# A change to a kernel

A Trainium2 kernel in raw Bass. Each change is traced through the code before it is run; then its result is given, and at the end why.

## The inputs

From the reference program:

~~~python
D_MODEL = 1024
BATCH = 1
SEQ = 512
DEPTH = 1
CHUNK = 64
D_MIX = D_MODEL
HEAD_DIM = 64
ATT_WIDTH = 3 * D_MIX // 8
ATT_HEADS = ATT_WIDTH // HEAD_DIM
ATT_PAST_CHUNKS = 8
ATT_BAND = (ATT_PAST_CHUNKS + 1) * CHUNK
REL_CLIP = 128
ML_WIDTH = 3 * D_MIX // 8
ML_HEADS = ML_WIDTH // HEAD_DIM
CONV_WIDTH = 4
GLA_WIDTH = D_MIX - ATT_WIDTH - ML_WIDTH
GLA_HEADS = 4
GLA_DV = GLA_WIDTH // GLA_HEADS
GLA_DK = GLA_DV // 2
GLA_KW = GLA_HEADS * GLA_DK
GLA_RANK = 16
GLA_TAU = 16.0
IN_SPLITS = (ATT_WIDTH, ATT_WIDTH, ATT_WIDTH, ATT_WIDTH,
             ML_WIDTH, ML_WIDTH, ML_WIDTH, ML_WIDTH, ML_HEADS, ML_HEADS, ML_WIDTH,
             GLA_KW, GLA_KW, GLA_WIDTH, GLA_RANK, GLA_WIDTH)
D_IN = sum(IN_SPLITS)
EPS = 1e-6
NEG = -1e30
DEPTH_2 = 2
MEM_LEN = 256
N_MIXERS = 3
N_MIX_HEADS = 12
MIX_WIDTH = N_MIX_HEADS * HEAD_DIM
N_MEM_HEADS = 4
MEM_WIDTH = N_MEM_HEADS * HEAD_DIM
OUT_WIDTH = MIX_WIDTH + MEM_WIDTH
Q_BLOCK = 128
MLA_Q_RANK = 256
MLA_KV_RANK = 128
def setup_inputs(seed=0):
    out = dict(first_inputs(seed))
    for name, value in second_inputs(seed + 1).items():
        if name != "x":
            out[name + "_2"] = value
    return out
def setup_inputs(seed=0):
    import zlib
    import numpy as np
    out = dict(_drawn_inputs(seed))
    spreads = {}
    factors = {'b_alpha': 3.353,
     'rel_bias': 8.0,
     'mem_norm_2': 8.0,
     'mem_q_gain_2': 8.0,
     'mem_k_gain_2': 8.0,
     'fox_q_gain_2': 3.997,
     'fox_k_gain_2': 4.813,
     'mla_qa_norm_2': 8.0,
     'mla_kva_norm_2': 5.508,
     'mla_q_gain_2': 8.0,
     'mla_k_gain_2': 8.0,
     'ffn_conv_b_2': 5.606}
    for name, (base, spread) in spreads.items():
        noise = np.random.default_rng([zlib.crc32(name.encode()), seed]).standard_normal(out[name].shape)
        drawn = base * np.exp(spread * noise) if base else spread * noise
        out[name] = jnp.asarray(drawn.astype(out[name].dtype))
    for name, factor in factors.items():
        out[name] = (out[name] * factor).astype(out[name].dtype)
    return out
~~~

## The kernel

This version passes the check below. Parts that the changes do not touch are left out, as marked.

~~~python
import itertools
from contextlib import ExitStack, contextmanager
import numpy as np
import concourse.bass as bass
from concourse import mybir
F32 = mybir.dt.float32
F32R = mybir.dt.float32r
BF16 = mybir.dt.bfloat16
I32 = mybir.dt.int32
ALU = mybir.AluOpType
ACT = mybir.ActivationFunctionType
AX = mybir.AxisListType.X
MUL, ADD, SUB, MAX, MIN = ALU.mult, ALU.add, ALU.subtract, ALU.max, ALU.min
P = 128
T = 512
# ... lines 16 to 78 left out
class Signal:
    def __init__(self, K, sem):
        self.K, self.sem, self.n = K, sem, 0
    def up(self, *names, frees=(), by=1):
        self.n += by
        for name in names:
            assert self.K.counting or self.K.value[name] == (self, self.n), name
            self.K.value[name] = (self, self.n)
        for name in frees:
            self.K.freed.setdefault(name, {})[id(self)] = (self, self.n)
        return self.sem, by
    def last(self):
        return self, self.n
class Waits:
    def __init__(self, e, K):
        self.e, self.K, self.seen = e, K, {}
    def wait_ge(self, signal, value):
        if value > self.seen.get(id(signal), 0):
            self.seen[id(signal)] = value
            self.e.wait_ge(signal.sem, value)
class Ring:
    def __init__(self, K, buffers, place=None):
        self.K, self.buffers, self.place, self.n = K, buffers, {} if place is None else place, 0
        K.rings.append(self)
# ... lines 103 to 106 left out
    def go_on_at(self, i):
        self.n = i
    def take(self, q, name):
        b = self.buffers[self.n % len(self.buffers)]
        self.n += 1
        self.place[name] = b
        return b.take(q, name)
    def __getitem__(self, name):
        return self.place.get(name, self.buffers[0]).t
class Buffer:
    def __init__(self, K, t, after=()):
        self.K, self.t, self.after, self.holder = K, t, after, None
    def take(self, q, name):
        if self.holder is not None:
            for signal, value in self.K.freed.get(self.holder, {}).values():
                q.wait_ge(signal, value)
            assert self.K.counting or self.holder in self.K.freed, (self.holder, name)
        else:
            for event in self.after:
                q.wait_ge(*self.K.at(event))
        self.holder = name
        return self.t
class Counted:
    def then_inc(self, sem, by):
        return self
class Counting:
    ins = Counted()
    def wait_ge(self, sem, value):
        pass
# ... lines 136 to 140 left out
class Kernel:
    def at(self, name):
        if self.counting:
            return self.value.get(name, (self.pe, 0))
        return self.value[name]
    def bank(self, name):
        return self.in_bank.get(name, self.RA.buffers[0]).t
# ... lines 148 to 150 left out
    def chunk(self, q, *key):
        i = self.nchunk
        self.nchunk += 1
        if self.counting:
            self.order.append(key)
            self.first_step.append(self.step)
        assert self.order[i] == key
        q.wait_ge(*self.at(("wlo", i)))
        kt, n = CHUNKS[key][3], CHUNKS[key][5]
        hi, lo = (w[i % 3][:, 0:kt * n].rearrange("p (k n) -> p k n", k=kt) for w in (self.whi, self.wlo))
        return i, hi, lo
    def used(self, i):
        if self.counting:
            self.last_step[i] = self.step
        return "wused", i
# ... lines 166 to 208 left out
def mm3(e, o, lh, ll, rh, rl, start, stop):
    e.matmul(o, lh, rh, start=start, stop=False)
    e.matmul(o, lh, rl, start=False, stop=False)
    return e.matmul(o, ll, rh, start=False, stop=stop)
class Parts:
    def __init__(self, gen, hi, lo, base=0):
        self.gen, self.hi, self.lo, self.base = gen, hi, lo, base
def pe_fm(e, q, K, key, x, kt, n, ring=None, rows=P, name=None):
    i, hi, lo = K.chunk(q, *key)
    o = (ring or K.RA).take(q, name or key)[0:rows, 0:n]
    for k in range(kt):
        q.wait_ge(*K.at((x.gen, "hi", k)))
        q.wait_ge(*K.at((x.gen, "lo", k)))
        z = mm3(e, o, hi[:, k, :], lo[:, k, :], x.hi[:, k, 0:n], x.lo[:, k, 0:n], k == 0, k == kt - 1)
    z.then_inc(*K.pe.up(name or key, K.used(i)))
def pe_pair(e, q, K, keys, x, kt, n, ring=None):
# ... lines 225 to 227 left out
        for key, (i, hi, lo), o in zip(keys, two, outs):
# ... lines 229 to 235 left out
def pe_tm(e, q, K, key, g, x, tiles, cols, mid=None):
    outs = []
    i, hi, lo = K.chunk(q, key, g, 0)
    for c in range(tiles):
        outs.append(K.RA.take(q, (key, g, "c", c))[:, 0:cols])
        for k in range(4):
            q.wait_ge(*K.at((x.gen, "hi", k)))
            q.wait_ge(*K.at((x.gen, "lo", k)))
            z = mm3(e, outs[c], x.hi[:, k, c * P:(c + 1) * P], x.lo[:, k, c * P:(c + 1) * P],
                    hi[:, k, :], lo[:, k, :], k == 0, False)
    z.then_inc(*K.pe.up(K.used(i)))
    if mid:
        mid()
    yield
    i, hi, lo = K.chunk(q, key, g, 1)
    for c in range(tiles):
        for k in range(4):
            q.wait_ge(*K.at((x.gen, "hi", k + 4)))
            q.wait_ge(*K.at((x.gen, "lo", k + 4)))
            z = mm3(e, outs[c], x.hi[:, k + 4, c * P:(c + 1) * P], x.lo[:, k + 4, c * P:(c + 1) * P],
                    hi[:, k, :], lo[:, k, :], False, k == 3)
        z.then_inc(*K.pe.up((key, g, "c", c), *([K.used(i)] if c == tiles - 1 else [])))
        yield
def pe_tiles(e, q, K, key, g, x, tiles, cols, extra=None):
    two = [K.chunk(q, key, g, half) for half in range(2)]
    for c in range(tiles):
        b = K.RP.take(q, (key, g, "c", c))
        for k in range(8):
            i, hi, lo = two[k // 4]
            q.wait_ge(*K.at((x.gen, "hi", k)))
            q.wait_ge(*K.at((x.gen, "lo", k)))
            z = mm3(e, b[:, 0:cols], x.hi[:, k, c * P:(c + 1) * P], x.lo[:, k, c * P:(c + 1) * P],
                    hi[:, k % 4, :], lo[:, k % 4, :], k == 0, k == 7)
        z.then_inc(*K.pe.up((key, g, "c", c), *([K.used(i) for i, hi, lo in two] if c == tiles - 1 else [])))
        if extra:
            extra(c)
        yield
def pe_turn(e, q, K, name, src, tiles, ring=None):
# ... lines 274 to 277 left out
def act_hi(e, q, K, name, bank, hi, scale=None):
# ... lines 279 to 284 left out
def dve_lo(e, q, K, name, bank, made, lo, hi, scale=None):
# ... lines 286 to 292 left out
def act_rstd(e, q, K, name, o, i, n, frees=()):
# ... lines 294 to 305 left out
    q.wait_ge(*K.at((name, "sq", tiles - 1, 1)))
# ... lines 307 to 316 left out
    def mset(name, ap, v, after=None):
# ... lines 318 to 344 left out
    e.tensor_copy(K.onesr[:], K.ones[:]).then_inc(*K.dve.up("onesr"))
# ... lines 346 to 584 left out
def dve_den(e, q, K):
# ... lines 586 to 589 left out
    def conv(m):
        b = K.bank(("mqk", m))
        t = K.tmp["cv", m]
        for s in range(1, 4):
            q.wait_ge(*K.at(("cv", m, s - 1)))
            e.scalar_tensor_tensor(out=t[:, s:T], in0=b[:, 0:T - s], scalar=K.col("conv_w", 4 * m + 3 - s), in1=t[:, s:T],
                                   op0=MUL, op1=ADD).then_inc(*K.dve.up(("cv", m, s), frees=[("mqk", m)] * (s == 3)))
# ... lines 597 to 621 left out
    for c in range(4):
# ... lines 623 to 628 left out
        if c == 1:
            dve_log_sigmoid(e, q, K, "fr", K.fr, 6)
            e.tensor_tensor_scan(K.Fsum, ones6, K.fr, 0.0, MUL, ADD).then_inc(*K.dve.up("Fsum"))
# ... lines 632 to 634 left out
        if c == 2:
# ... lines 636 to 638 left out
            e.tensor_tensor(K.em, K.Fsum, K.Am, ADD).then_inc(*K.dve.up("FA"))
# ... lines 640 to 646 left out
    e.tensor_tensor_scan(K.bT[:], K.ones[:, 0:1].to_broadcast([P, T]), al, 0.0, MUL, ADD).then_inc(
# ... lines 648 to 667 left out
    for c in range(4):
# ... lines 669 to 671 left out
        e.tensor_tensor(t, t, K.G[:, c, :], ADD).then_inc(*K.dve.up(("mg", "both", c)))
# ... lines 673 to 699 left out
def pool_den(e, q, K):
# ... lines 701 to 704 left out
    q.wait_ge(*K.pool.last())
    e.memset(K.U[0:64, :, 0:64], NEG).then_inc(*K.pool.up("U"))
    q.wait_ge(*K.pool.last())
    e.memset(K.mva[:, :, :, 64:65], 1.0).then_inc(*K.pool.up("mva1"))
    yield from steps(26)
    for c in range(4):
        q.wait_ge(*K.at("gains1"))
        q.wait_ge(*K.at(("G0", c)))
        q.wait_ge(*K.pool.last())
# ... lines 714 to 716 left out
    for c in range(4):
# ... lines 718 to 720 left out
        q.wait_ge(*K.pool.last())
        e.tensor_tensor(y, y, K.tmp["agt", c][:, 0:384], MUL).then_inc(*K.pool.up(("ya", c), frees=[("agt", c)]))
        yield
    for c in range(4):
        q.wait_ge(*K.at(("gg", "silu", c)))
        q.wait_ge(*K.pool.last())
        e.tensor_tensor(K.gg[:, c, :], K.gg[:, c, :], K.ggn[:], MUL).then_inc(*K.pool.up(("gg", c)))
        yield
def pool_masks(e, q, K):
    q.wait_ge(*K.at(("att", "fin", 2)))
    q.wait_ge(*K.pool.last())
    for i, b in enumerate(K.kl.buffers + K.ql.buffers):
        q.wait_ge(*K.pool.last())
        e.memset(b.t[:], 0.0).then_inc(*K.pool.up("levels0" if i == 3 else ("levels0", i)))
    q.wait_ge(*K.pool.last())
    e.memset(K.msk[:], 0.0).then_inc(*K.pool.up("msk0"))
    for li in range(3, 7):
# ... lines 738 to 740 left out
        q.wait_ge(*K.pool.last())
# ... lines 742 to 749 left out
def sp_again(e, q, K):
    x = K.d["x"].rearrange("a (c p) n -> p (a c) n", p=P)
    mem = K.d["mem_2"].rearrange("a (c p) n -> p (a c) n", p=P)
# ... lines 753 to 759 left out
    q.wait_ge(*K.at(("gl", "O", 3)))
    for c in range(2):
        e.dma_start(K.memt[:, c, :], mem[:, c, :]).then_inc(*K.mem_in[c].up(("mem_in", c), by=16))
    yield
class Head:
    def __init__(self, q, k, v, width, ready, v_ready, causal=False, bias=None, prep=None, low=None, add=None,
                 paired=False):
# ... lines 767 to 773 stand in the diff
        self.items = []
# ... lines 775 to 798 stand in the diff
        at = [(t, A.items[t][1], A.heads[A.items[t][0]], A.n(t), A.S.take(q, (A.name, "S", t))) for t in ts]
        z = {}
        for t, i, H, n, b in at:
            for r in H.ready:
                q.wait_ge(*K.at(r))
# ... lines 804 to 816 left out
        for t, i, H, n, b in at:
            z[t].then_inc(*K.pe.up((A.name, "S", t), frees=H.prep(None) if H.prep and i == 3 else ()))
# ... lines 819 to 821 left out
        q.wait_ge(*K.at((A.name, "P", t)))
        for j in range(n // P):
            z = e.transpose(b[:, j * P:(j + 1) * P], A.P[A.name, "P", t][:, j * P:(j + 1) * P], K.ident[:])
        z.then_inc(*K.pe.up((A.name, "T", t), frees=[(A.name, "P", t)]))
# ... lines 826 to 835 stand in the diff
                q.wait_ge(*K.at(r))
            z = e.matmul(o, A.pt[A.name, "pt", t][:, j * P:(j + 1) * P], A.heads[h].v(j), start=j == 0, stop=j == n // P - 1)
        z.then_inc(*K.pe.up((A.name, "pv", t), frees=[(A.name, "pt", t)]))
    for t in A.steps:
        if A.prep(t):
            for which in ("q", "k"):
                name, src, nz = A.prep(t)(which)
# ... lines 843 to 848 left out
        if 0 <= t < N and A.scored(t):
            score(A.scored(t))
        if 3 <= t <= N + 2:
# ... lines 852 to 862 left out
def act_att(e, q, K, A):
    N = len(A.items)
    def soft(t):
# ... lines 866 to 868 left out
        q.wait_ge(*K.at((A.name, "mx", t)))
        src = A.st[A.name, "s", t] if A.heads[h].bias else K.bank((A.name, "S", t))
        e.activation(p[:, 0:n], src[:, 0:n], ACT.Exp, bias=A.mx[:, h, i:i + 1], accum_out=A.rs[:, h, i:i + 1]).then_inc(
# ... lines 872 to 892 left out
def dve_att(e, q, K, A):
    N = len(A.items)
    def soft(t):
        h, i = A.items[t]
        n, m = A.n(t), A.mx[:, h, i:i + 1]
        if A.heads[h].bias:
            s = A.st.take(q, (A.name, "s", t))
            q.wait_ge(*K.at("U"))
            q.wait_ge(*K.at((A.name, "S", t)))
            e.tensor_tensor_reduce(s[:, 0:n], K.bank((A.name, "S", t))[:, 0:n], A.heads[h].bias(n), 1.0, -3e38, ADD, MAX,
                                   m).then_inc(*K.dve.up((A.name, "mx0", t), frees=[(A.name, "S", t)]))
            q.wait_ge(*K.at((A.name, "mx0", t)))
            e.tensor_scalar(m, m, -1.0, None, MUL).then_inc(*K.dve.up((A.name, "mx", t)))
        else:
            q.wait_ge(*K.at((A.name, "S", t)))
            e.tensor_reduce(m, K.bank((A.name, "S", t))[:, 0:n], AX, MAX, negate=True).then_inc(*K.dve.up((A.name, "mx", t)))
# ... lines 909 to 915 stand in the diff
        q.wait_ge(*K.at((A.name, "rr", p)))
        for i in range(4):
            ov = b[:, :].rearrange("p (h i n) -> p h i n", h=2, i=4)[:, :, i, :]
            e.tensor_tensor(A.out(p, i), ov, rr[:, :, i:i + 1].to_broadcast([P, 2, 64]), MUL).then_inc(
                *K.dve.up((A.name, "fin", p) if i == 3 else (A.name, "fin", p, i), frees=[(A.name, "O", p)] * (i == 3)))
    for t in A.steps:
        if A.prep(t):
            for which in ("q", "k"):
                name, scale, r = A.prep(t)(which + "h")
                hi, lo = K.mring[which][name]
                q.wait_ge(*K.at((name, "hi")))
                e.scalar_tensor_tensor(out=lo[:], in0=K.bank((name, "T"))[0:96, :], scalar=scale, in1=hi[:].bitcast(F32),
                                       op0=MUL, op1=SUB).then_inc(*K.dve.up((name, "lo"), frees=[(name, "T")]))
        if 1 <= t <= N:
            soft(t - 1)
        if A.st is None and 3 <= t <= N + 2:
# ... lines 932 to 939 stand in the diff
            dve_lo(e, q, K, (A.gen, "lo", kt), (A.name, "yT", p), (A.gen, "hi", kt), K.hlo[:, kt, :], K.hhi[:, kt, :])
        yield
def att_heads(K):
    def head(h):
# ... lines 944 to 971 left out
def pe_ml(e, q, K):
    for u in range(ML_STEPS):
# ... lines 974 to 979 left out
        at = [(h, J, K.RS1.take(q, ("ml", "S", h, J))) for h, J in ml_pair(u)]
# ... lines 981 to 986 left out
        if 4 <= u < 16:
# ... lines 988 to 998 left out
            if u % 2 == 1:
                z.then_inc(*K.pe.up(("ml", "O", h), frees=[("ml", "s", h)]))
        yield
def act_ml(e, q, K):
    for u in range(ML_STEPS):
# ... lines 1004 to 1012 left out
        for h in range(6):
            if u == ml_out(h):
                q.wait_ge(*K.at(("ml", "O", h)))
# ... lines 1016 to 1026 left out
def dve_ml(e, q, K):
    for u in range(ML_STEPS):
# ... lines 1029 to 1038 left out
        for h in range(6):
# ... lines 1040 to 1050 left out
            if u == ml_out(h) + 1:
                q.wait_ge(*K.at(("ml", "q", h)))
                e.tensor_reduce(K.small[:, 32 + 4 * h:36 + 4 * h],
                                K.tmp["ml", "q", h][:, 0:256].rearrange("p (i n) -> p i n", i=4),
                                AX, ADD).then_inc(*K.dve.up(("ml", "qsum", h), frees=[("ml", "q", h)]))
# ... lines 1056 to 1065 left out
def pool_ml(e, q, K):
    for u in range(ML_STEPS):
        for h, J in ml_pair(u):
            d = K.dts["ml", "d", h, J][:, 0:P]
            q.wait_ge(*K.at(("ml", "dexp", h, J)))
            q.wait_ge(*K.pool.last())
# ... lines 1072 to 1207 left out
def dve_gla(e, q, K):
# ... lines 1209 to 1230 left out
    def last(i):
# ... lines 1232 to 1302 left out
def act_wo1(e, q, K):
    def square(which, gi, c):
# ... lines 1305 to 1308 left out
        e.activation(t[:, 0:n], K.xt[:, c, g0:g0 + n], ACT.Square,
                     accum_out=K.sqs[:, c, "vw".index(which), gi:gi + 1]).then_inc(
# ... lines 1311 to 1314 left out
    for n, (gi, c) in enumerate(ITEMS):
# ... lines 1316 to 1318 left out
        if gi == 0 and c == 2:
            act_token_squares(e, q, K, "mem", K.memt, 2, 160, "mem_in")
            q.wait_ge(*K.at(("mem", "sum")))
# ... lines 1322 to 1332 left out
    q.wait_ge(*K.at(("wo1", "sums")))
    act_rstd(e, q, K, ("wo1", "r"), K.small[:, 136:140], K.small[:, 128:136:2], D)
    q.wait_ge(*K.at(("wo1", "sums2")))
# ... lines 1336 to 1341 left out
    for i in range(2):
        t = K.tmp.take(q, ("mksq", i))
        q.wait_ge(*K.at(("memk", i)))
        e.activation(t[:, 0:256], K.bank(("memk", i))[:, 0:256], ACT.Square).then_inc(*K.act.up(("mk", "sq", i)))
# ... lines 1346 to 1348 left out
def dve_wo1(e, q, K):
    def gained(gi, c):
# ... lines 1351 to 1353 left out
        q.wait_ge(*K.at(("wo1", "v", gi, c, "sum")))
        e.tensor_tensor(w, w, K.fgr[:, g0:g0 + n], MUL).then_inc(*K.dve.up(("wo1", "w", gi, c)))
# ... lines 1356 to 1358 left out
    for n, (gi, c) in enumerate(ITEMS):
        g0, w = GROUPS[gi]
        q.wait_ge(*K.at(("wo1", gi, "c", c)))
        q.wait_ge(*K.at("x2_in"))
        e.tensor_tensor(K.xt[:, c, g0:g0 + w], K.bank(("wo1", gi, "c", c))[:, 0:w], K.xt[:, c, g0:g0 + w], ADD).then_inc(
# ... lines 1364 to 1383 left out
    r, rs = K.small[:, 136:140], K.small[:, 140:144]
    q.wait_ge(*K.at(("wo1", "w", 2, 3, "sum")))
    e.tensor_reduce(K.small[:, 128:136].rearrange("p (c v) -> p c v", c=4), K.sqs, AX, ADD).then_inc(*K.dve.up(("wo1", "sums")))
    q.wait_ge(*K.at(("wo1", "r")))
    e.tensor_tensor(rs, K.small[:, 129:136:2], r, MUL).then_inc(*K.dve.up(("wo1", "sums1")))
    q.wait_ge(*K.at(("wo1", "sums1")))
    e.tensor_tensor(rs, rs, r, MUL).then_inc(*K.dve.up(("wo1", "sums2")))
    q.wait_ge(*K.at(("wo1", "s")))
    e.tensor_tensor(rs, rs, r, MUL).then_inc(*K.dve.up(("wo1", "rs")))
    yield
    q.wait_ge(*K.at(("wo1", "rs")))
    q.wait_ge(*K.at(("wo1", 2, "c", 3)))
# ... lines 1396 to 1399 left out
    for i in range(2):
        q.wait_ge(*K.at(("mk", "sq", i)))
# ... lines 1402 to 1406 left out
def pool_wo1(e, q, K):
    q.wait_ge(*K.pool.last())
    e.memset(K.sqs, 0.0).then_inc(*K.pool.up("sqs0"))
    yield
def act_square(e, q, K, s, k, parts=None):
    t = K.tmp.take(q, ("sq", s, k))
    q.wait_ge(*K.at(("x", s, k)))
    e.activation(t[:], K.xT[:, k, :], ACT.Square).then_inc(*K.act.up(("sq", s, k)))
    if parts is not None and k < 7:
        act_part(e, q, K, parts, ("sq", s, k))
# ... lines 1417 to 1420 left out
def pool_part(e, q, K, parts, name):
    hi, lo = parts[name, "parts"]
    q.wait_ge(*K.at((name, "hi")))
    q.wait_ge(*K.pool.last())
    e.tensor_tensor(lo[:], K.tmp[name][:], hi[:].bitcast(F32), SUB).then_inc(*K.pool.up((name, "lo"), frees=[name]))
def pe_sum_parts(e, q, K, parts, name, o, w, start, stop, made):
    hi, lo = parts[name, "parts"]
    q.wait_ge(*K.at((name, "lo")))
    e.matmul(o, w[:], hi[:], start=start, stop=False)
    e.matmul(o, w[:], lo[:], start=False, stop=stop).then_inc(*K.pe.up(made, frees=[(name, "parts")]))
def pe_sum_whole(e, q, K, s, k):
    q.wait_ge(*K.at("ones"))
    q.wait_ge(*K.at(("sq", s, k)))
    e.matmul(K.bank(("stat", s))[:], K.ones[:], K.tmp["sq", s, k][:], start=k == 0, stop=k == 7).then_inc(
# ... lines 1435 to 1438 left out
def act_norm(e, q, K, s, gen):
    rb = K.hold.take(q, ("rb", s))
    q.wait_ge(*K.at(("sum", s, 7)))
    act_rstd(e, q, K, ("rb", s), rb[:], K.bank(("stat", s))[:], D, frees=[("stat", s)])
    for k in range(8):
        q.wait_ge(*K.at((gen, "n", k)))
        e.copy(K.hhi[:, k, :], K.tmpd[gen, k][:]).then_inc(*K.act.up((gen, "hi", k)))
    yield
def dve_norm(e, q, K, s, gen, gname, g0):
    for k in range(8):
        t = K.tmpd.take(q, (gen, k))
        q.wait_ge(*K.at(("rb", s)))
        e.scalar_tensor_tensor(out=t[:], in0=K.xT[:, k, :], scalar=K.col(gname, g0 + k), in1=K.hold["rb", s][:], op0=MUL,
                               op1=MUL).then_inc(*K.dve.up((gen, "n", k), frees=[("rb", s)] * (k == 7)))
        if k % 2 == 0:
            q.wait_ge(*K.at((gen, "hi", k)))
# ... lines 1455 to 1457 left out
def pool_norm(e, q, K, gen):
    for k in range(1, 8, 2):
        q.wait_ge(*K.at((gen, "hi", k)))
        q.wait_ge(*K.pool.last())
        e.tensor_tensor(K.hlo[:, k, :], K.tmpd[gen, k][:], K.hhi[:, k, :].bitcast(F32), SUB).then_inc(
# ... lines 1463 to 1471 left out
def pe_fox(e, q, K):
    x = Parts("h2", K.hhi, K.hlo)
    def sums(j):
        o = K.RA.take(q, ("fs", j))
        q.wait_ge(*K.at("blkr"))
        pe_sum_parts(e, q, K, K.sq0, ("fsq", j), o[:], K.blkr, True, True, ("fs", j))
    pe_fm(e, q, K, ("ff", 0), x, 8, T)
    b = K.RA.take(q, "mksum")
    q.wait_ge(*K.at("blk"))
    for i in range(2):
        q.wait_ge(*K.at(("mk", "sq", i)))
# ... lines 1483 to 1485 left out
    pe_fm(e, q, K, ("fm", 0), x, 8, T)
    yield
    for j in range(1, 14):
        pe_fm(e, q, K, FOX_JOBS[j], x, 8, T)
        sums(j - 1)
        if j < 9:
            q.wait_ge(*K.at(("x1", 3)))
# ... lines 1493 to 1499 stand in the diff
        q.wait_ge(*K.at(FOX_JOBS[j]))
        e.activation(t[:], K.bank(FOX_JOBS[j])[:], ACT.Square).then_inc(*K.act.up(("fsq", j)))
        act_part(e, q, K, K.sq0, ("fsq", j))
    def norm(j):
# ... lines 1504 to 1506 left out
        hi, lo, g = fox_out(K, j)
        if lo is not None:
# ... lines 1509 to 1535 left out
def dve_fox(e, q, K):
    def norm(j):
        hi, lo, g = fox_out(K, j)
# ... lines 1539 to 1559 left out
    e.tensor_tensor_scan(K.cum[:], K.ones[0:12, 0:1].to_broadcast([12, T]), K.fpre[:], 0.0, MUL, ADD).then_inc(*K.dve.up("cum"))
# ... lines 1561 to 1592 left out
def pool_fox(e, q, K):
    def low(j):
        hi, lo, g = fox_out(K, j)
        if lo is not None:
            q.wait_ge(*K.at(("fh", j)))
            q.wait_ge(*K.pool.last())
            e.tensor_tensor(lo, K.tmp["fr", j][:], hi.bitcast(F32), SUB).then_inc(*K.pool.up(("fl", j), frees=[("fr", j)]))
    yield
    q.wait_ge(*K.pool.last())
# ... lines 1602 to 1616 left out
def fox_heads(K):
    def head(h):
        hf, m = half(h), h // 2
        return Head(lambda i: K.fqh[hf, m, i * P:(i + 1) * P], lambda n: K.fkh[hf, m, 0:n],
                    lambda j: K.fv[:, j, h * 64:(h + 1) * 64], lambda i: P * (i + 1),
                    [("fh", 2 + m), ("fl", 2 + m), ("fh", 8 + m), ("fl", 8 + m), ("cb", 64), "selb"],
                    lambda j: [("fv", j, h // 6)], True,
# ... lines 1624 to 1653 stand in the diff
    up, down, (ahi, alo, cr) = f"up{l}", f"down{l}", K.ff[l]
    pe_pair(e, q, K, [(up, 0), (up, 22)], x, 8, T)
    yield
    for hv in range(2):
        for ct in range(11):
            ch = 11 * hv + ct
            if ch:
                pe_fm(e, q, K, (up, ch), x, 8, T)
            yield
            if ch:
                pe_fm(e, q, K, (up, 22 + ch), x, 8, T)
            yield
        yield
        if hv == 1 and l == 0:
            K.STAT.take(q, ("stat", 2))
        for m in range(8):
# ... lines 1670 to 1675 left out
            z.then_inc(*K.pe.up((down, hv, m), K.used(i)))
# ... lines 1677 to 1688 left out
    up, down, (ahi, alo, cr) = f"up{l}", f"down{l}", K.ff[l]
# ... lines 1690 to 1736 left out
def dve_ffn(e, q, K, l):
    up, down, (ahi, alo, cr) = f"up{l}", f"down{l}", K.ff[l]
    def conv(key, ch):
        b, t = K.bank(key), cr[key, "cr"]
        for s in (1, 2):
            q.wait_ge(*K.at((key, f"c{s - 1}")))
            e.scalar_tensor_tensor(out=t[:, s:T], in0=b[:, 0:T - s], scalar=K.col(f"cw{l}", 3 * ch + 2 - s), in1=t[:, s:T],
                                   op0=MUL, op1=ADD).then_inc(*K.dve.up((key, f"c{s}"), frees=[key] * (s == 2)))
# ... lines 1745 to 1749 left out
    for hv in range(2):
# ... lines 1751 to 1759 left out
        for m in range(8):
            q.wait_ge(*K.at((down, hv, m)))
            done = (("x", "half", l, m), ("x", 2, m) if l == 0 else ("x", "out", m))[hv]
            if hv:
                q.wait_ge(*K.at(("x", "half", l, m)))
            e.tensor_tensor(K.xT[:, m, :], K.bank((down, hv, m))[:], K.xT[:, m, :], ADD).then_inc(
# ... lines 1766 to 1772 left out
def pool_ffn(e, q, K, l):
    up, down, (ahi, alo, cr) = f"up{l}", f"down{l}", K.ff[l]
    def mult(ch):
# ... lines 1776 to 1778 left out
        q.wait_ge(*K.pool.last())
        e.tensor_tensor(g[:], g[:], v[:], MUL).then_inc(*K.pool.up(("gated", l, ch), frees=[((up, 22 + ch), "cr")]))
    def low(hv, ct):
        g = cr[(up, 11 * hv + ct), "cr"]
        q.wait_ge(*K.at(("ahi", l, hv, ct)))
        q.wait_ge(*K.pool.last())
# ... lines 1785 to 1825 left out
def pool_rope(e, q, K):
    inv = np.float32(10000.0) ** (-np.arange(0, 32, 2, dtype=np.float32) / np.float32(32))
    for j in range(16):
        q.wait_ge(*K.pool.last())
        e.memset(K.ivf[:, j:j + 1], float(np.float32(inv[j]))).then_inc(*K.pool.up("ivf" if j == 15 else ("ivf", j)))
def dve_rope(e, q, K):
# ... lines 1832 to 1835 left out
    def done(name):
        return K.dve.up(("rope", name))
# ... lines 1838 to 1867 left out
def pe_lat(e, q, K):
    x = Parts("h3", K.hhi, K.hlo)
    def sums(name, j, start, stop, take):
        if take:
            K.RO.take(q, name)
        q.wait_ge(*K.at(("lsq", j)))
        z = e.matmul(K.bank(name)[:], K.ones[:], K.tmp["lsq", j][:], start=start, stop=stop)
        z.then_inc(*K.pe.up(name if stop else (name, j), frees=[("lsq", j)]))
# ... lines 1876 to 1936 left out
def dve_lat(e, q, K):
# ... lines 1938 to 1968 left out
    e.tensor_tensor(x2, t4[2], t4[3], ADD).then_inc(*K.dve.up("krr"))
# ... lines 1970 to 1977 left out
def pe_group(e, q, K, j, ring, last_norm=False):
    hi, lo = K.lhi, K.llo
    for c in range(4):
# ... lines 1981 to 1987 left out
        z.then_inc(*K.pe.up(("gq", j, c), *([K.used(i)] if c == 3 else [])))
# ... lines 1989 to 1991 left out
    for c in range(4):
# ... lines 1993 to 1996 left out
        mm3(e, b[:], hi[:, 2, c * P:(c + 1) * P], lo[:, 2, c * P:(c + 1) * P], wh[:, 0, :], wl[:, 0, :], True,
            True).then_inc(*K.pe.up(("gkv", j, c), *([K.used(i)] if c == 3 else [])))
# ... lines 1999 to 2001 left out
def act_group(e, q, K, j, last_norm=False):
# ... lines 2003 to 2006 left out
    def square(name, x, c):
        t = K.tmp.take(q, (name, j, c, "sq"))
        e.activation(t[:, 0:384], x[:, c].rearrange("p h n -> p (h n)"), ACT.Square).then_inc(*K.act.up((name, j, c, "sq")))
    def rstd(name, r):
        q.wait_ge(*K.at((name, j, 3, "sum")))
# ... lines 2012 to 2050 left out
def dve_group(e, q, K, j, last_norm=False):
# ... lines 2052 to 2056 left out
    def sums(name, r, c):
        q.wait_ge(*K.at((name, j, c, "sq")))
        e.tensor_reduce(r[:, 4 * c:4 * c + 4], K.tmp[name, j, c, "sq"][:, 0:384].rearrange("p (h n) -> p h n", h=4), AX,
                        ADD).then_inc(*K.dve.up((name, j, c, "sum"), frees=[(name, j, c, "sq")]))
# ... lines 2061 to 2078 left out
def pool_group(e, q, K, j, last_norm=False):
# ... lines 2080 to 2087 left out
    def scale(name, x, r):
        s = x[:].rearrange("p c h n -> p (c h) n")
        q.wait_ge(*K.at((name, j, "r")))
        q.wait_ge(*K.pool.last())
        e.tensor_tensor(s, s, r.unsqueeze(2).to_broadcast([P, 16, 96]), MUL).then_inc(*K.pool.up((name, j, "normed")))
    q.wait_ge(*K.at("krr"))
    q.wait_ge(*K.pool.last())
# ... lines 2095 to 2101 left out
    q.wait_ge(*K.pool.last())
    e.tensor_tensor(r4[0], x1, cb, MUL).then_inc(*K.pool.up(("turn", j, 0)))
    q.wait_ge(*K.pool.last())
    e.tensor_tensor(r4[1], x2, sb, MUL).then_inc(*K.pool.up(("turn", j, 1)))
    yield
    q.wait_ge(*K.pool.last())
    e.tensor_tensor(r4[2], x1, sb, MUL).then_inc(*K.pool.up(("turn", j, 2)))
    q.wait_ge(*K.pool.last())
# ... lines 2110 to 2112 left out
    q.wait_ge(*K.pool.last())
    e.tensor_tensor(x1, r4[0], r4[1], SUB).then_inc(*K.pool.up(("turn", j, 4)))
    q.wait_ge(*K.pool.last())
    e.tensor_tensor(x2, r4[2], r4[3], ADD).then_inc(*K.pool.up(("qrope", j)))
# ... lines 2117 to 2125 left out
def mla_heads(K):
    def head(h):
        j = h // 4
        def prep(which):
# ... lines 2130 to 2138 left out
        return Head(lambda i: part("q", 0)[:, i * P:(i + 1) * P], lambda n: part("k", 0)[:, 0:n],
                    lambda s: K.vts[j][:, s, h % 4, :], lambda i: P * (i + 1),
                    [(("mq", h), "lo"), (("mk", h), "lo")], lambda s: [("vz", j, 3)], True, prep=prep,
                    low=lambda i, n: (part("q", 1)[:, i * P:(i + 1) * P], part("k", 1)[:, 0:n]))
    return [head(h) for h in range(12)]
def weave(*parts):
    at = [((i + 0.5) / n, k, name) for k, (name, n) in enumerate(parts) for i in range(n)]
    return [name for _, _, name in sorted(at)]
def schedule():
    out = ["init"] + ["x"] * 2 + ["den"] * 4 + ["den", "att", "att"] * 17
    ml = weave(("ml", 18), ("den", 14))
# ... lines 2150 to 2157 stand in the diff
        for s in range(n):
# ... lines 2159 to 2167 stand in the diff
DENSE = list(itertools.accumulate(range(len(SCHEDULE)), lambda last, g: last if SCHEDULE[g] in CORES else g))
def run(e, q, K, signal, stages, ahead=None, behind=None):
    begun = {}
    for g, name in enumerate(SCHEDULE):
        K.step = g
        if name[0:3] == "bar":
            if signal:
                K.value[name, id(signal)] = (signal, signal.n)
            if signal is not K.pe:
# ... lines 2177 to 2191 left out
    K.nchunk = 0
# ... lines 2193 to 2203 left out
    K.nhi = 0
# ... lines 2205 to 2216 left out
    K.nlo = 0
# ... lines 2218 to 2241 left out
    K.nload = 0
# ... lines 2243 to 2248 left out
def memory(nc, K, ctx):
    def sb(name, shape, dt=F32, scope=ctx):
        return scope.enter_context(nc.sbuf_tensor(name, shape, dt))
# ... lines 2252 to 2263 left out
    K.in_bank = {}
    K.RA, K.STAT = Ring(K, banks[0:7], K.in_bank), Ring(K, banks[7:8], K.in_bank)
    K.RS, K.RT, K.RO = (Ring(K, b, K.in_bank) for b in (banks[0:4], banks[4:6], banks[6:8]))
    K.RS1, K.RT1, K.RO1 = (Ring(K, b, K.in_bank) for b in (banks[0:3], banks[3:5], banks[5:6]))
    K.RS2, K.RT2, K.RO2, K.RO0 = (Ring(K, b, K.in_bank) for b in (banks[0:2], banks[2:4], banks[4:6], banks[4:5]))
    K.RG, K.RP = (Ring(K, b, K.in_bank) for b in (banks[0:6], banks[6:8]))
    K.ident, K.identb, K.maskb = sb("ident", [P, P]), sb("identb", [P, P], BF16), sb("maskb", [P, P], BF16)
    K.zerob = sb("zerob", [P, P], BF16)
    K.ones, K.blk = sb("ones", [P, P]), sb("blk", [P, P])
    K.onesr, K.blkr = sb("onesr", [P, P], F32R), sb("blkr", [P, P], F32R)
    K.epsc, K.vc, K.small = sb("epsc", [P, 1]), sb("vc", [P, NVEC]), sb("small", [P, 256])
    K.sqs = K.small[:, 96:128].rearrange("p (c v g) -> p c v g", c=4, v=2)
    K.fb, K.sinT, K.cosT = sb("fb", [12, 1]), sb("sinT", [P, 4, 16]), sb("cosT", [P, 4, 16])
    K.gs, K.selb, K.gs1, K.gq96 = sb("gs", [P, 4]), sb("selb", [P, 12], BF16), sb("gs1", [P, 1]), sb("gq96", [96, 2])
    ctx.enter_context(nc.sbuf_tensor("phase", [P, 96], F32, align_bytes=512))
    K.stage = [sb(f"wstage{i}", [P, CAP]) for i in range(3)]
    K.whi = [sb(f"whi{i}", [P, CAP], F32R) for i in range(3)]
    K.wlo = [sb(f"wlo{i}", [P, CAP], F32R) for i in range(3)]
    K.hhi, K.hlo, K.xT = sb("hhi", [P, 8, T], F32R), sb("hlo", [P, 8, T], F32R), sb("xT", [P, 8, T])
    K.tmp = ring("tmp", 5, [P, T])
    K.tmpd = Ring(K, [Buffer(K, b.t) for b in K.tmp.buffers[3:5]])
    K.hold = ring("hold", 1, [P, T])
    K.kmn, K.kmg, K.vmem = sb("kmn", [P, 2, 256]), sb("kmg", [P, 2, 256]), sb("vmem", [P, 2, 256])
    K.yt = K.xT[:].rearrange("p a b -> p (a b)").rearrange("p (c n) -> p c n", c=4)
    K.fr = K.hold.buffers[0].t[0:6, :]
    K.Fsum = K.em = K.kmg[0:6].rearrange("p a b -> p (a b)")
    with above(0) as s:
        K.bT, K.gts, K.aj = sb("bT", [P, T], scope=s), sb("gts", [70, T], scope=s), sb("aj", [6, T], scope=s)
        K.Am = K.gts[64:70, :]
        K.gml, K.ggn, K.wal = sb("gml", [P, 384], scope=s), sb("ggn", [P, 256], scope=s), sb("wal", [48, P], scope=s)
        K.bg, K.acol, K.ecol = sb("bg", [12, 1], scope=s), sb("acol", [P, 4, 6], scope=s), sb("ecol", [P, 4, 6], scope=s)
        K.mden, K.nref = sb("mden", [P, 6, 4], scope=s), sb("nref", [P, 3], scope=s)
        mx, rs = sb("att_mx", [P, 6, 4], scope=s), sb("att_rs", [P, 6, 4], scope=s)
    with above(10240) as s:
        K.mva, K.cqk, K.G = sb("mva", [P, 4, 6, 65], scope=s), sb("cqk", [P, 6, T], scope=s), sb("G", [P, 4, 384], scope=s)
    with above(10240) as s:
        K.mh, K.ml = sb("mh", [P, 8, 256], F32R, s), sb("ml", [P, 8, 256], F32R, s)
        K.memt = sb("memt", [P, 2, D], scope=s)
    with above(10240) as s:
        K.ATT, K.gg = sb("ATT", [P, 4, 4, P], scope=s), sb("gg", [P, 4, 256], scope=s)
        K.AXT = [sb(f"AX{J}", [P, 4, (3 - J) * P], scope=s) for J in range(3)]
    with above(35328) as s:
        K.aqh, K.aql, K.akh, K.akl = (sb(n, [P, 3, T], F32R, s) for n in ("aqh", "aql", "akh", "akl"))
        K.av, K.U = sb("av", [P, 4, 384], scope=s), sb("U", [P, 6, 512], scope=s)
        K.att = Attention("att", att_heads(K), (K.RS2, K.RT2, K.RO2), ring("att_P", 3, [P, T], s), ring("att_pt", 3, [P, T], s),
                          ring("att_s", 2, [P, T], s), mx, rs,
                          lambda p, i: K.yt[:, i, p * P:(p + 1) * P].rearrange("p (h n) -> p h n", h=2))
    with above(35328) as s:
        K.dts, K.scs, K.hm = ring("dt", 3, [P, T], s), ring("scm", 4, [P, 1280], s), sb("hm", [P, 4, 6, 64], scope=s)
        K.kl, K.ql, K.lt = ring("kl", 2, [P, T], s, ["levels0"]), ring("ql", 2, [P, T], s, ["levels0"]), ring("lt", 3, [P, T], s)
        K.qlp, K.ltp = Ring(K, K.ql.buffers[::-1], K.ql.place), Ring(K, K.lt.buffers, K.lt.place)
# ... lines 2315 to 2325 left out
    with ExitStack() as s:
        K.fqh, K.fql, K.fkh, K.fkl = (sb(n, [P, 6, T], F32R, s) for n in ("fqh", "fql", "fkh", "fkl"))
        K.fv, late = sb("fv", [P, 4, 768], scope=s), ("x1T", 7)
        y = ring("y0_", 2, [P, 4, P], s, [late])
        pt = ring("fox_pt", 1, [P, T], s, [late])
# ... lines 2331 to 2333 left out
        with ExitStack() as s2:
            K.sq0 = pairs("sq0", 2, [P, T], s2)
        with ExitStack() as s2:
            with ExitStack() as s3:
# ... lines 2338 to 2344 stand in the diff
            ahi, alo = sb(f"ahi{l}", [P, 11, T], F32R, s), sb(f"alo{l}", [P, 11, T], F32R, s)
            cr = ring(f"cr{l}_", 4, [P, T], s)
            if l == 0:
                K.posi, K.posf, K.ivf = sb("posi", [P, 4], I32, s), sb("posf", [P, 4], scope=s), sb("ivf", [P, 16], scope=s)
# ... lines 2349 to 2355 left out
    with ExitStack() as s:
# ... lines 2357 to 2367 left out
        with ExitStack() as s2:
            pt = ring("mla_pt", 3, [P, T], s2)
# ... lines 2370 to 2460 left out
~~~

## The check

Each version is built for the chip and then run in the instruction-level simulator with its race detector on. The run must end, and the outputs must be finite and agree with the reference within bounds. A version can fail by a data race, a semaphore race, a deadlock, NaN or inf, wrong values, a read of memory that it has not written, or a refusal by the build. The simulator fills memory that was never written with NaN and refuses most reads of bytes that still belong to an earlier tile. The race detector takes semaphore waits and drains, with what follows from them, as order. Queue order serves between TensorE's matmuls and transposes, except in the row-tile case below; on another engine it does not order a compute instruction's write after an earlier compute instruction's read, whatever the distance. It also counts as data races, when nothing orders them, two engines on one PSUM bank and 32-partition quadrant, reads included; two matmuls from different row tiles of one tiling mode into one bank and quadrant; and two Pool instructions in which different Q7 cores both read or both write the same 16 partitions, the cores being counted from each operand's start partition. A wait on an engine's compute instruction covers its earlier compute instructions. Most reads of SBUF or PSUM bytes last written under another tensor's name are refused, padding included.

## Change 1, to the kernel above

~~~diff
--- before.py
+++ after.py
@@ -767,7 +767,7 @@
         self.q, self.k, self.v, self.width, self.ready, self.v_ready = q, k, v, width, ready, v_ready
         self.causal, self.bias, self.prep, self.low, self.add, self.paired = causal, bias, prep, low, add, paired
 class Attention:
-    def __init__(self, name, heads, rings, P, pt, st, mx, rs, out, gen=None, y=None):
+    def __init__(self, name, heads, rings, P, pt, st, mx, rs, out, gen=None, y=None, given=None):
         self.name, self.heads, self.pt, self.st, self.mx, self.rs = name, heads, pt, st, mx, rs
         self.out, self.gen, self.y, self.P = out, gen, y, P
         self.S, self.T, self.O = rings
@@ -775,24 +775,29 @@
         for h in range(0, len(heads), 2):
             order = [(i, s) for i in range(4) for s in range(2)] if heads[h].paired else [(i, s) for s in range(2) for i in range(4)]
             self.items += [(h + s, i) for i, s in order]
+        if given:
+            assert sorted(given) == sorted(self.items)
+            self.items = given
+        self.first = {h: min(t for t, item in enumerate(self.items) if item[0] == h) for h in range(len(heads))}
+        self.begin = {min(self.first[h], self.first[h + 1]): h // 2 for h in range(0, len(heads), 2)}
+        self.last = [max(t for t, item in enumerate(self.items) if item[0] // 2 == p) for p in range(len(heads) // 2)]
         self.steps = range(-2, len(self.items) + 8)
     def n(self, t):
         h, i = self.items[t]
         return self.heads[h].width(i)
     def scored(self, t):
         if self.heads[self.items[t][0]].paired:
-            return [t, t + 1] if t % 2 == 0 else []
+            return [t, t + 1] if self.items[t][0] % 2 == 0 else []
         return [t]
     def prep(self, t):
-        h = (t + 2) // 4
-        if (t + 2) % 4 == 0 and h < len(self.heads) and self.heads[h].prep is not None:
-            return self.heads[h].prep
+        for h, t0 in self.first.items():
+            if t + 2 == t0:
+                return self.heads[h].prep
         return None
+    def done(self, t):
+        return self.last.index(t) if t in self.last else None
     def post(self, t):
-        p = (t - 14) // 8
-        if self.gen and t >= 14 and (t - 14) % 8 == 0 and p < len(self.heads) // 2:
-            return p
-        return None
+        return self.done(t - 7) if self.gen else None
 def pe_att(e, q, K, A):
     N = len(A.items)
     def score(ts):
@@ -826,10 +831,10 @@
     def pv(t):
         h, i = A.items[t]
         n = A.n(t)
-        if t % 8 == 0:
-            A.O.take(q, (A.name, "O", t // 8))
+        if t in A.begin:
+            A.O.take(q, (A.name, "O", h // 2))
         at = ((h % 2) * 4 + i) * 64
-        o = K.bank((A.name, "O", t // 8))[:, at:at + 64]
+        o = K.bank((A.name, "O", h // 2))[:, at:at + 64]
         q.wait_ge(*K.at((A.name, "pt", t)))
         for j in range(n // P):
             for r in A.heads[h].v_ready(j):
@@ -909,7 +914,7 @@
     def finish(p):
         b = K.bank((A.name, "O", p))
         rr = A.rs[:, 2 * p:2 * p + 2, :]
-        q.wait_ge(*K.at((A.name, "pv", 8 * p + 7)))
+        q.wait_ge(*K.at((A.name, "pv", A.last[p])))
         e.reciprocal(rr, rr).then_inc(*K.dve.up((A.name, "rr", p)))
         if A.y is not None:
             A.y.take(q, (A.name, "y", p))
@@ -932,8 +937,8 @@
             n = A.n(t - 3)
             o = A.pt.take(q, (A.name, "pt", t - 3))
             dve_evac(e, q, K, (A.name, "pt", t - 3), (A.name, "T", t - 3), o[:, 0:n], K.bank((A.name, "T", t - 3))[:, 0:n])
-        if 5 <= t <= N + 4 and (t - 5) % 8 == 7:
-            finish((t - 5) // 8)
+        if A.done(t - 5) is not None:
+            finish(A.done(t - 5))
         p = A.post(t)
         if p is not None:
             kt = (p + 6) % 8
@@ -1493,7 +1498,7 @@
             pe_turn(e, q, K, ("x1T", j - 1), lambda c: K.x1[:, c, (j - 1) * P:j * P], 4)
         yield
     yield from pe_tm(e, q, K, "fv", 0, x, 4, 384, lambda: sums(13))
-    yield from pe_tm(e, q, K, "fv", 1, x, 4, 384)
+    yield from pe_tiles(e, q, K, "fv", 1, x, 4, 384)
 def act_fox(e, q, K):
     def square(j):
         t = K.tmp.take(q, ("fsq", j))
@@ -1624,30 +1629,72 @@
                     low=lambda i, n: (K.fql[hf, m, i * P:(i + 1) * P], K.fkl[hf, m, 0:n]),
                     add=lambda n: (K.selb[0:76, h:h + 1].to_broadcast([76, P]), K.cb[0:76, 0:n]), paired=True)
     return [head(h) for h in range(12)]
+def fox_order():
+    mem = [[(h + s, i) for s in range(2)] for h in (0, 2) for i in range(4)]
+    out = []
+    for h in range(4, 16, 2):
+        for i in range(4):
+            if i == 0 or (i == 2 and h < 8):
+                out += mem.pop(0)
+            out += [(h, i), (h + 1, i)]
+    return out
+LATE = 5
 def pe_out(e, q, K, l):
     x = Parts(f"o{l}", K.hhi, K.hlo)
     s = 1 + 2 * l
-    K.STAT.take(q, ("stat", s))
-    for m in range(8):
-        pe_fm(e, q, K, (f"wo{l}", m), x, 8, T)
-        if m:
-            pe_sum_parts(e, q, K, K.sqo[l], ("sq", s, m - 1), K.bank(("stat", s))[:], K.onesr, m == 1, False, ("sum", s, m - 1))
-        yield
+    early = [k for k in range(8) if k != LATE]
+    def begin(m):
+        return (m, *K.chunk(q, f"wo{l}", m), K.RA.take(q, (f"wo{l}", m)))
+    def products(tile, ks, first=False, last=False):
+        m, i, hi, lo, b = tile
+        for k in ks:
+            q.wait_ge(*K.at((x.gen, "hi", k)))
+            q.wait_ge(*K.at((x.gen, "lo", k)))
+            z = mm3(e, b[:], hi[:, k, :], lo[:, k, :], x.hi[:, k, :], x.lo[:, k, :], first and k == ks[0], last and k == ks[-1])
+        if last:
+            z.then_inc(*K.pe.up((f"wo{l}", m), K.used(i)))
+    def sums(m):
+        if m == 0:
+            K.STAT.take(q, ("stat", s))
+        pe_sum_parts(e, q, K, K.sqo[l], ("sq", s, m), K.bank(("stat", s))[:], K.onesr, m == 0, False, ("sum", s, m))
+    K.RA.go_on_at(0)
+    t0 = begin(0)
+    products(t0, early, first=True)
+    yield
+    t1 = begin(1)
+    products(t1, early[0:4], first=True)
+    products(t0, [LATE], last=True)
+    products(t1, early[4:] + [LATE], last=True)
+    yield
+    for m in range(2, 8):
+        t = begin(m)
+        products(t, range(4), first=True)
+        if m == 2:
+            sums(0)
+        products(t, range(4, 8), last=True)
+        sums(m - 1)
+        yield
+def out_steps():
+    return [()] + [(0, 1)] + [(m,) for m in range(2, 8)]
 def act_out(e, q, K, l):
-    for m in range(8):
-        act_square(e, q, K, 1 + 2 * l, m, K.sqo[l])
+    for ms in out_steps():
+        for m in ms:
+            act_square(e, q, K, 1 + 2 * l, m, K.sqo[l])
         yield
 def dve_out(e, q, K, l):
-    for m in range(8):
-        q.wait_ge(*K.at((f"wo{l}", m)))
-        if l == 0:
-            q.wait_ge(*K.at(("x", 0, m)))
-        e.tensor_tensor(K.xT[:, m, :], K.bank((f"wo{l}", m))[:], K.xT[:, m, :], ADD).then_inc(
-            *K.dve.up(("x", 1 + 2 * l, m), frees=[(f"wo{l}", m)]))
+    for ms in out_steps():
+        for m in ms:
+            q.wait_ge(*K.at((f"wo{l}", m)))
+            if l == 0:
+                q.wait_ge(*K.at(("x", 0, m)))
+            e.tensor_tensor(K.xT[:, m, :], K.bank((f"wo{l}", m))[:], K.xT[:, m, :], ADD).then_inc(
+                *K.dve.up(("x", 1 + 2 * l, m), frees=[(f"wo{l}", m)]))
         yield
 def pool_out(e, q, K, l):
-    for m in range(7):
-        pool_part(e, q, K, K.sqo[l], ("sq", 1 + 2 * l, m))
+    for ms in out_steps():
+        for m in ms:
+            if m < 7:
+                pool_part(e, q, K, K.sqo[l], ("sq", 1 + 2 * l, m))
         yield
 def pe_ffn(e, q, K, l):
     x = Parts(f"f{l}", K.hhi, K.hlo)
@@ -2150,8 +2197,9 @@
     for i in range(4):
         ml.insert([k for k, name in enumerate(ml) if name == "ml"][13 + i], "masks")
     out += ml + ["again", "den"] + weave(("gla", 15), ("den", 7)) + ["den", "gla", "again"]
-    out += ["wo1"] * 19 + ["fox", "bar4"] + ["fox"] * 25 + ["foxatt"] * 74
-    out += ["out0"] * 8 + ["bar5", "norm1"] + ["ffn0"] * 63 + ["norm2", "bar6"]
+    out += ["wo1"] * 19 + ["fox", "bar4"] + ["fox"] * 19
+    out += ["fox", "foxatt", "foxatt"] * 5 + ["foxatt"] * 61
+    out += ["out0"] + ["foxatt"] * 3 + ["out0"] * 7 + ["bar5", "norm1"] + ["ffn0"] * 63 + ["norm2", "bar6"]
     out += ["lat"] * 5 + ["group0"] * 8
     side = {}
     for t0, n, name in ((-1, 9, "group0"), (7, 17, "group1")):
@@ -2159,9 +2207,9 @@
             side.setdefault(t0 + s, []).append(name)
     for s in range(17):
         side.setdefault(27 + (s // 2 if s < 8 else s - 4), []).append("group2")
-    for t in range(-2, 72):
+    for t in range(-2, 69):
         out += ["mlaatt"] + side.get(t, [])
-    out += ["out1"] * 8 + ["bar7", "norm3"] + ["ffn1"] * 64
+    out += ["out1"] + ["mlaatt"] * 3 + ["out1"] * 7 + ["bar7", "norm3"] + ["ffn1"] * 64
     return out
 SCHEDULE = schedule()
 CORES = {"att", "ml", "gla", "masks", "again"}
@@ -2338,7 +2386,7 @@
                 pt.buffers += ring("fox_pt1", 2, [P, T], s3, [("fs", 13)]).buffers
                 K.foxatt = Attention("fox", mem_heads(K, 0, K.mqT) + fox_heads(K), (K.RS, K.RT, K.RO), K.tmp, pt, None, sb("fox_mx", [P, 16, 4], scope=s3),
                                      sb("fox_rs", [P, 16, 4], scope=s3),
-                                     lambda p, i: y["fox", "y", p][:, i, :].rearrange("p (h n) -> p h n", h=2), "o0", y)
+                                     lambda p, i: y["fox", "y", p][:, i, :].rearrange("p (h n) -> p h n", h=2), "o0", y, fox_order())
             K.sqo = [pairs("sq2", 1, [P, T], s2, [("fox", "pv", 63), ("fox", "fin", 7)])]
     def feed_forward(l):
         with ExitStack() as s:
~~~

### Trace

1. Hunks in order.
   - `Attention.__init__` gains `given`, `first`, `begin` and `last`. `scored`, `prep`, `done` and `post` are driven by these.
   - `pv` takes an O bank when `t in A.begin` and names it `h // 2`.
   - `finish` waits on `A.last[p]`, and its trigger becomes `A.done(t - 5)`.
   - `pe_fox` makes the second fv group with `pe_tiles` (ring `K.RP`, banks 6 and 7) instead of `pe_tm` (ring `K.RA`).
   - `fox_order` and `LATE` are new. `pe_out` splits tile 0 around k-tile 5 and restarts `K.RA` at 0.
   - The act, dve and pool out stages follow `out_steps`.
   - `schedule` overlaps fox with foxatt, foxatt with out0, and mlaatt with out1.
   - `K.foxatt` receives `fox_order()`.

2. Item indices from `fox_order`. `mem` has 8 entries: (0,1) with i = 0..3, then (2,3) with i = 0..3.
   - h=4: mem (0,0),(1,0) at t 0,1; (4,0),(5,0) at 2,3; (4,1),(5,1) at 4,5; i=2 with h<8 pops mem i=1 at 6,7; then 8,9 and 10,11.
   - h=6: mem i=2 at 12,13; (6,0),(7,0) at 14,15; (6,1),(7,1) at 16,17; mem i=3 at 18,19; then 20..23.
   - h=8: mem (2,0),(3,0) at 24,25; own items 26..33.
   - h=10: mem at 34,35; own 36..43. h=12: mem at 44,45; own 46..53. h=14: mem at 54,55; own 56..63.
   - Pops are 2+2+1+1+1+1 = 8, and items are 16+48 = 64. `sorted(given) == sorted(self.items)` holds, so no assertion stops the build here.

3. Derived tables. `begin` is {0: pair 0, 2: pair 2, 14: pair 3, 24: pair 1, 26: pair 4, 36: pair 5, 46: pair 6, 56: pair 7}. `last` is [19, 55, 11, 23, 33, 43, 53, 63]. `scored` takes both items when the head is even. Each even-head item is followed directly by its odd partner at an even t, so every pair is scored once.

4. Step counts. foxatt is 10 + 61 + 3 = 74, which matches `range(-2, 72)`. The first out0 step follows 71 foxatt steps, so it lies after t = 68. Pair 7 is posted at t = 63 + 7 = 70, writing kt = (7+6)%8 = 5 = `LATE`. `pe_out` touches k-tile 5 no earlier than in its second stage. Pair 6 posts at t = 60, so the early k-tiles are issued before it. out0 has 8 yields in `pe_out` and 8 entries in `out_steps`. This closes.

5. fv tiles on banks 6 and 7. `pe_fox` yields 2 + 13 + 5 times before `pe_tiles`, so its tiles are made in the 21st to 24th fox steps. None is before the interleave; they are in its first four rounds. The rings share `Buffer` objects through `banks`, so `K.RO.take` meets the holder ("fv", 1, "c", c) and waits for its frees. The evacuation lines are left out. Group 1 serves heads with h // 6 = 1, guarded by `v_ready`. Nothing printed here fails.

6. Can the two O banks carry the new order? `K.RS, K.RT, K.RO = (... banks[0:4], banks[4:6], banks[6:8])` gives RO two buffers. `take` picks `self.buffers[self.n % len(self.buffers)]` and advances n by one. Whatever the starting parity, call the buffers X and Y.
   - t=0: `A.O.take(q, ("fox","O",0))` takes X.
   - t=2: pair 2 takes Y.
   - t=14: pair 3 takes X again, whose `holder` is ("fox","O",0).

   The only takes of RO in this interval are those in `pv`. The fv tiles go through RP, whose separate counter does not move RO's.

7. What does the take at t=14 wait for? `Buffer.take` runs `for signal, value in self.K.freed.get(self.holder, {}).values(): q.wait_ge(signal, value)`. The name ("fox","O",0) is freed in `finish(0)` by the DVE increment with `frees=[(A.name, "O", p)] * (i == 3)`. `finish(0)` begins with `q.wait_ge(*K.at((A.name, "pv", A.last[p])))`, that is ("fox","pv",19).

8. Could pv 19 be issued before pv 14? `pe_att` walks t upward over one PE program, and pv 19 follows pv 14 in it. The wait stands on the PE queue in front of pv(14), and the sequencer does not pass it. So PE waits at item 14 for DVE's `fin` of pair 0, and DVE waits for PE's pv 19, five items later. The cycle is closed and independent of timing.

9. Could the wait be missing instead? An earlier counting pass fills `K.freed`, and in the real pass `assert self.K.counting or self.holder in self.K.freed` requires the name to be there. Since `done(19)` returns 0, `finish(0)` is called at t = 24 and registers the name. The value is the final DVE count of that increment, which no earlier DVE instruction can reach. Ring lines 103 to 106 are left out, but `take` is printed whole and they cannot widen RO beyond the buffers given at construction. The suspicion therefore stands.

10. Is it the only such place? Pair 3 would hold X, and pair 1 takes Y at t=24 after pair 2 (last 11), which is fine. Pair 4 takes X at 26 after pair 3 (last 23), also fine. Pair 5 takes Y at 36 while pair 1 runs to 55. That is a second cycle of the same kind, met later. Three accumulators are open or needed at once where two banks exist.

11. Is the space inside one bank an escape? One pair fills `((h % 2) * 4 + i) * 64`, up to column 7*64+64 = 512 fp32. The Trainium skill's PSUM page gives a bank as 2 KiB, 512 fp32 values, so the pair uses it all and no sharing is possible.

12. The mla side. `given` is None, so `begin` is 0, 8, 16, ... and `last` is 7, 15, ..., as before. `first` gives prep at t+2 = 4h, the old rule. `mlaatt` steps are 71 + 3 = 74. The out1 split matches step 4. No fault appears there.

13. Weighing. Nothing found before foxatt item 14 breaks: the item list is a permutation, the step counts agree, and the fv tiles reach banks 6 and 7 through shared holders. At item 14, TensorE waits for the freeing of pair 0's O bank, which needs item 19's product from the same queue. This happens on every schedule, whether the build or the simulator reports it. The forecast is a deadlock in the fox attention.

Verdict before the run: it deadlocks (chance of passing: 3 in 100).

### Result

The version deadlocked.

~~~text
DeadlockException: Deadlock detected!
simulate(): machine quiescent with 42 timeline(s) still parked — deadlock:
  core 0 I-12056: parked on SemWait { wait: SyncWait { sync_type: semaphore, id: 100, ant_name: Some("product"), wait_mode: sem_ge_imm, wait_value: Some(349), wait_reg: None }, receive_overhead_ns: 11 }
  core 0 I-13949: parked on SemWait { wait: SyncWait { sync_type: semaphore, id: 101, ant_name: Some("scalar_made"), wait_mode: sem_ge_imm, wait_value: Some(523), wait_reg: None }, receive_overhead_ns: 8 }
  core 0 I-14627: parked on SemWait { wait: SyncWait { sync_type: semaphore, id: 102, ant_name: Some("vector_made"), wait_mode: sem_ge_imm, wait_value: Some(612), wait_reg: None }, receive_overhead_ns: 0 }
  core 0 I-3193: parked on SemWait { wait: SyncWait { sync_type: semaphore, id: 102, ant_name: Some("vector_made"), wait_mode: sem_ge_imm, wait_value: Some(490), wait_reg: None }, receive_overhead_ns: 29 }
  core 0 I-3207: parked on DeviceAcqui
~~~

## Trying a fix

Steps 6 to 8 found it: I-3193, parked on vector_made 490, is likely TensorE's wait at item 14, and product 349 a wait that TensorE then starves. Steps 9 and 10 stand. A repair must give the long-lived mem pairs one RO bank and the fox pairs the other.

~~~diff
--- before.py
+++ after.py
@@ -776,4 +776,5 @@
             order = [(i, s) for i in range(4) for s in range(2)] if heads[h].paired else [(i, s) for s in range(2) for i in range(4)]
             self.items += [(h + s, i) for i, s in order]
+        self.lanes = given is not None
         if given:
             assert sorted(given) == sorted(self.items)
@@ -833,4 +834,6 @@
         n = A.n(t)
         if t in A.begin:
+            if A.lanes:
+                A.O.go_on_at(0 if h < 4 else 1)
             A.O.take(q, (A.name, "O", h // 2))
         at = ((h % 2) * 4 + i) * 64
~~~

Bank 6 then carries items 0 to 19 and 24 to 55; bank 7 carries 2 to 11, 14 to 23, 26 to 33, 36 to 43, 46 to 53 and 56 to 63. Every holder ends before the next take, so no wait points forward. Two items at most separate fox pairs, but finishing needs only earlier TensorE steps. The remaining risk is a second fault in the overlap with fv or out0, whose evacuations are partly left out; passing is likelier than not. Chance of passing: 77 in 100.

The patched version passed the check.

The run confirms that pinning removes the cycle and that the overlaps with fv and out0, partly left out, hide no second fault in the simulator; the patched version was not run on a chip. The patch cures the fault, adds no wait and gives up only the rotation in the fox attention. "Steps 9 and 10 stand" is false for step 10's "Three accumulators": two at a time are needed. "A repair must" is too strong: an item order in which the last holder of the picked buffer has ended at each take, as before the change, needs no pinning.

## Why change 1 failed

The rule comes from the code: `Ring.take` picks a buffer by `self.n % len(self.buffers)`, whether it is free or not, and `Buffer.take` waits for its last holder's frees. A holder must therefore end on items issued earlier on the same queue.

Before the change, `if t % 8 == 0` began each pair after the previous one's last item, so the same ring was safe.

A chip would hang too, because the waits are in the program; the Trainium skill's hang page names unsatisfiable semaphore waits as a cause (not run).

The trace in hindsight. The forecast was right; steps 6 to 8 decided it.

Step 10 is false in "Three accumulators are open or needed at once": at t=14 only pairs 0 and 3 are, since pair 2 ended at 11, and at t=36 only pairs 1 and 5, since pair 4 ended at 33. Two banks suffice, as the patched version shows; the rotation picks the busy one.

The second cycle it named, pair 5 at 36 against pair 1 until 55, follows from the code (not run); the patched version removes it with the same lines.

Step 4 takes pair 6 (t = 60) as the bound for the early k-tiles, but by step 3's table pair 1 ends at 55 and posts last among them, at t = 62 with kt = 7. That is still before the first out0 step, so the conclusion holds.

Step 5 left the fv evacuation open and step 9 relied on a counting pass of which only parts are printed. Step 8 rests on the left-out lines that call `pv`. The pass of the patched version settles the evacuation for the simulator; the deadlock, where a missing name would have failed the assertion, agrees with steps 8 and 9.

To carry over. When work items that share a rotating ring of accumulators are reordered, list each accumulator's first and last item and check that the freeing of the buffer the rotation picks at each take, on whatever engine it is done, needs only items issued earlier on the queue that takes it; a free buffer elsewhere in the ring does not help.
